# A change to a kernel

A Trainium2 kernel in Tile. Each change is traced through the code before it is run; then its result is given, and at the end why.

## The inputs

From the reference program:

~~~python
D_MODEL = 1024
BATCH = 1
SEQ = 512
DEPTH = 2
DEC_BATCH = 1
DEC_SEQ = 256
PAST_LEN = 128
GRID_W = 64
HEAD_DIM = 64
D_FF = 2752
NORM_EPS = 1e-6
ROPE_THETA = 10000.0
Q_BLOCK = 128
NA_HEADS = 8
NA_WIN_ROWS = 8
NA_WIN_COLS = 16
MLA_HEADS = 8
MLA_Q_RANK = 384
MLA_KV_RANK = 256
MLA_NOPE_DIM = 64
MLA_ROPE_DIM = 32
MLA_V_DIM = 64
GQA_HEADS = 16
GQA_KV_HEADS = 4
N_EVEN = (DEPTH + 1) // 2
N_ODD = DEPTH // 2
NA_WIDTH = NA_HEADS * HEAD_DIM
AB_IN_WIDTH = 3 * NA_WIDTH + MLA_Q_RANK + MLA_KV_RANK + MLA_ROPE_DIM
AB_OUT_WIDTH = NA_WIDTH + MLA_HEADS * MLA_V_DIM
C_OUT_WIDTH = GQA_HEADS * HEAD_DIM
C_IN_WIDTH = C_OUT_WIDTH + 2 * GQA_KV_HEADS * HEAD_DIM
kernel_name = "hybrid_grid_encoder_na_mla_gqa"
_drawn_inputs = setup_inputs
def setup_inputs(seed: int = 0) -> dict:
    key = jax.random.key(seed)
    ks = jax.random.split(key, 24)
    def dense(k, shape, fan_in):
        return jax.random.normal(k, shape, jnp.float32) * (fan_in ** -0.5)
    def gain(k, shape):
        return 1.0 + 0.02 * jax.random.normal(k, shape, jnp.float32)
    return {
        "x_prompt": jax.random.normal(ks[0], (BATCH, SEQ, D_MODEL), jnp.float32),
        "x_sample": jax.random.normal(ks[1], (DEC_BATCH, DEC_SEQ, D_MODEL), jnp.float32),
        "norm_ffn1": gain(ks[2], (DEPTH, D_MODEL)),
        "ffn1_wg": dense(ks[3], (DEPTH, D_MODEL, D_FF), D_MODEL),
        "ffn1_wu": dense(ks[4], (DEPTH, D_MODEL, D_FF), D_MODEL),
        "ffn1_wd": dense(ks[5], (DEPTH, D_FF, D_MODEL), D_FF),
        "norm_mix": gain(ks[6], (DEPTH, D_MODEL)),
        "ab_w_in": dense(ks[7], (N_EVEN, D_MODEL, AB_IN_WIDTH), D_MODEL),
        "ab_na_bias": 0.02 * jax.random.normal(ks[8], (N_EVEN, NA_HEADS, 2 * NA_WIN_ROWS - 1, 2 * NA_WIN_COLS - 1), jnp.float32),
        "ab_q_norm": gain(ks[9], (N_EVEN, MLA_Q_RANK)),
        "ab_w_uq": dense(ks[10], (N_EVEN, MLA_Q_RANK, MLA_HEADS * (MLA_NOPE_DIM + MLA_ROPE_DIM)), MLA_Q_RANK),
        "ab_kv_norm": gain(ks[11], (N_EVEN, MLA_KV_RANK)),
        "ab_w_ukv": dense(ks[12], (N_EVEN, MLA_KV_RANK, MLA_HEADS * (MLA_NOPE_DIM + MLA_V_DIM)), MLA_KV_RANK),
        "ab_w_out": dense(ks[13], (N_EVEN, AB_OUT_WIDTH, D_MODEL), AB_OUT_WIDTH),
        "c_w_in": dense(ks[14], (N_ODD, D_MODEL, C_IN_WIDTH), D_MODEL),
        "c_q_norm": gain(ks[15], (N_ODD, HEAD_DIM)),
        "c_k_norm": gain(ks[16], (N_ODD, HEAD_DIM)),
        "c_w_out": dense(ks[17], (N_ODD, C_OUT_WIDTH, D_MODEL), C_OUT_WIDTH),
        "norm_ffn2": gain(ks[18], (DEPTH, D_MODEL)),
        "ffn2_wg": dense(ks[19], (DEPTH, D_MODEL, D_FF), D_MODEL),
        "ffn2_wu": dense(ks[20], (DEPTH, D_MODEL, D_FF), D_MODEL),
        "ffn2_wd": dense(ks[21], (DEPTH, D_FF, D_MODEL), D_FF),
        "final_norm": gain(ks[22], (D_MODEL,)),
    }
def setup_inputs(seed=0):
    import zlib
    import numpy as np
    out = dict(_drawn_inputs(seed))
    spreads = {}
    factors = {'norm_ffn1': 4.479,
     'norm_mix': 8.0,
     'ab_na_bias': 8.0,
     'ab_q_norm': 8.0,
     'ab_kv_norm': 8.0,
     'c_q_norm': 8.0,
     'c_k_norm': 8.0,
     'norm_ffn2': 5.111,
     'final_norm': 2.825}
    for name, (base, spread) in spreads.items():
        noise = np.random.default_rng([zlib.crc32(name.encode()), seed]).standard_normal(out[name].shape)
        drawn = base * np.exp(spread * noise) if base else spread * noise
        out[name] = __import__('jax').numpy.asarray(drawn.astype(out[name].dtype))
    for name, factor in factors.items():
        out[name] = (out[name] * factor).astype(out[name].dtype)
    return out
~~~

## The kernel

This version passes the check below. Parts that the changes do not touch are left out, as marked.

~~~python
from collections import deque
from contextlib import ExitStack
import numpy as np
import concourse.bass as bass
import concourse.tile as tile
from concourse import mybir
from concourse.masks import make_identity
F32 = mybir.dt.float32
F32R = mybir.dt.float32r
AF = mybir.ActivationFunctionType
ALU = mybir.AluOpType
AX = mybir.AxisListType
E = mybir.EngineType
NOSYNC = mybir.DependencyInfo(mybir.DependencyClass.NoSync, mybir.DependencyReason.DATA)
P = 128
D = 1024
KT = D // P
DFF = 2752
NP_, NS = 512, 256
T = NP_ + NS
# ... lines 21 to 23 left out
HD = 64
NAH, MH, GH, GKV = 8, 8, 16, 4
QR, KVR, ROPE = 384, 256, 32
MD = HD + ROPE
BP, BS = 63, 127
TH = T // 2
HALVES = (slice(0, TH), slice(TH, T))
NEG = -1e30
def f32(ap):
    return ap.bitcast(F32)
# ... lines 34 to 47 left out
        self.k, self.pool, self.tag, self.bufs = k, pool, tag, bufs
        self.todo, self.raw, self.ready = deque(), deque(), deque()
# ... lines 50 to 52 left out
    def entry(self, load, prepare):
        self.todo.append((load, prepare))
    def fetch(self, n):
        while len(self.raw) < n and len(self.raw) < len(self.todo):
            self.raw.append(self.todo[len(self.raw)][0]())
# ... lines 58 to 61 left out
    def get(self, ahead=0):
        self.prefetch(1 + ahead)
        return self.ready.popleft()
# ... lines 65 to 88 left out
class Kernel:
    def __init__(self, tc, ctx, I):
        self.tc, self.nc, self.ctx, self.I = tc, tc.nc, ctx, I
        nc = self.nc
        self.const = ctx.enter_context(tc.tile_pool(name="const", bufs=1))
        self.dram = ctx.enter_context(tc.tile_pool(name="dram", bufs=1, space=bass.MemoryType.DRAM))
# ... lines 95 to 107 left out
        self.wp = ctx.enter_context(tc.tile_pool(name="w", bufs=3))
        self.gu = Weights(self, self.wp, "gu", 4)
# ... lines 110 to 112 left out
    def pool(self, name, bufs=1, side="left", **kw):
        return self.tc.tile_pool(name=name, bufs=bufs, side=side, reuse_waits="tile", **kw)
    def psum_pool(self, name, bufs=1):
        return self.tc.tile_pool(name=name, bufs=bufs, space=bass.MemoryType.PSUM, reuse_waits="tile")
    def other(self):
        return "left" if self.side == "right" else "right"
    def load_weight(self, parts, rows, n):
        raw = self.wp.tile([P, 1024], F32, tag="raw", name="raw")
        for view, src in parts(raw):
            self.nc.sync.dma_start(out=view, in_=src)
        return raw
    def split_weight(self, pool, tag, bufs, raw, rows, n):
        nc = self.nc
        hi = pool.tile([P, 1024], F32R, tag=tag + "h", name=tag + "h", bufs=bufs)
        lo = pool.tile([P, 1024], F32R, tag=tag + "l", name=tag + "l", bufs=bufs)
# ... lines 128 to 132 left out
        nc.scalar.copy(out=h, in_=r)
# ... lines 134 to 142 left out
    def open_next(self, kind, first=False):
        self.hpool = ExitStack()
        p = self.hpool.enter_context(self.pool("hp", side=self.side))
        if kind == "f":
            self.comb = {n: [p.tile([P, KT // 2, TH], F32R, name=f"{n}{q}") for q in "hl"] for n in ("b11", "b21")}
# ... lines 148 to 151 left out
    def open_x(self, first=False):
# ... lines 153 to 156 left out
        self.ss = p.tile([P, T], F32, name="ss")
# ... lines 158 to 160 left out
    def load_x(self, src, psum, stage, gain):
        nc = self.nc
        raws, g = [], None
# ... lines 164 to 171 left out
        for i, raw in enumerate(raws):
            c = slice(i * P, (i + 1) * P)
            for half in range(2):
                ps = psum.tile([P, 512], F32, tag="ps", name="ps")
# ... lines 176 to 186 left out
                self.norm_half(0, psum.tile([P, 512], F32, tag="ps", name="ps"), g)
# ... lines 188 to 193 left out
    def raw_stats(self, stage, raw, i):
        if i == 0:
            self.ms = self.const.tile([P, TT], F32, tag="ms", name="ms", bufs=2)
        sq = stage.tile([P, D], F32, name="xsq")
        self.nc.scalar.activation(out=sq, in_=raw, func=AF.Square, accum_out=self.ms[:, i:i + 1])
    def rstd(self, ms, a=0, b=TT, src=None):
        nc = self.nc
        nc.vector.tensor_scalar(out=ms[:, a:b], in0=ms[:, a:b] if src is None else src, scalar1=1.0 / D, scalar2=EPS, op0=ALU.mult, op1=ALU.add)
        nc.gpsimd.tensor_tensor(out=self.rc[:, a:b], in0=ms[:, a:b], in1=self.expo[:, a:b], op=ALU.pow)
    def spread(self, j, gain, q):
        nc = self.nc
        x, h, l = (t[:, j, HALVES[q]] for t in (self.x, self.h, self.l))
        nc.scalar.activation(out=h, in_=x, func=AF.Copy, scale=gain[:, j:j + 1])
        nc.vector.scalar_tensor_tensor(out=l, in0=x, scalar=gain[:, j:j + 1], in1=f32(h), op0=ALU.mult, op1=ALU.subtract)
        self.square(j, q)
    def square(self, j, q):
        nc = self.nc
        c = HALVES[q]
        if j == 0:
            nc.scalar.activation(out=self.ss[:, c], in_=self.x[:, j, c], func=AF.Square)
# ... lines 214 to 221 stand in the diff
        nc = self.nc
        rr = self.rstd_rows(q, ps)
        x = self.xn[q]
        for j in range(KT):
            nc.vector.scalar_tensor_tensor(out=x[:, j], in0=self.x[:, j, HALVES[q]], scalar=gain[:, j:j + 1], in1=rr,
                                           op0=ALU.mult, op1=ALU.mult)
            if j % 2:
                n, m = f"b{j // 4 + 1}{q + 1}", j % 4
                hi, lo = (t[:, m - 1:m + 1] for t in self.comb[n])
                nc.scalar.copy(out=hi, in_=x[:, j - 1:j + 1])
                nc.vector.tensor_tensor(out=lo, in0=x[:, j - 1:j + 1], in1=f32(hi), op=ALU.subtract)
    def combine(self, n, out, a, b):
        nc = self.nc
        nc.vector.tensor_tensor(out=out, in0=a, in1=b, op=ALU.subtract)
        hi, lo = self.comb[n]
        nc.scalar.copy(out=hi, in_=out)
        nc.vector.tensor_tensor(out=lo, in0=out, in1=f32(hi), op=ALU.subtract)
    def rstd_cols(self, ps, tiles=range(TT), exact=True):
# ... lines 240 to 242 left out
            sh = self.xp.tile([P, T], F32R, tag="sq", name="ssh", bufs=2)
            sl = self.xp.tile([P, T], F32R, tag="sq", name="ssl", bufs=2)
# ... lines 245 to 255 left out
    def rstd_rows(self, q, ps):
# ... lines 257 to 262 left out
        nc.vector.tensor_tensor(out=rl, in0=rc, in1=f32(rh), op=ALU.subtract)
        ident = self.ident.rearrange("p (o c) -> p o c", o=1).broadcast_to([P, n, P])
        for m, r in enumerate((rh, rl)):
            d = self.xp.tile([P, n, P], F32R, tag="sq", name="diag", bufs=2)
            nc.vector.tensor_tensor(out=d, in0=ident, in1=f32(r).rearrange("p (t o) -> p t o", o=1).broadcast_to([P, n, P]), op=ALU.mult)
            nc.tensor.matmul(ps[:, :TH], self.onesr, d.rearrange("p t c -> p (t c)"), start=m == 0, stop=m == 1)
        return ps[:, :TH]
    def gains(self, name, row):
        g = self.const.tile([P, KT], F32, name=f"g_{name}_{row}")
        with self.nc.allow_non_contiguous_dma(reason="a small vector onto partitions"):
            self.nc.sync.dma_start(out=g, in_=self.I[name][row].rearrange("(j p) -> p j", p=P))
        return g
    NS = 20
# ... lines 276 to 281 stand in the diff
        cols = lambda w, t: w.rearrange("(k p) f -> p k f", p=P)[:, :, t * P:(t + 1) * P]
        def both(raw, ws=(wg, wu)):
            r = raw.rearrange("p (k s c) -> p k s c", k=KT, s=2)
            return [(r[:, :, s, :], w.rearrange("(k p) f -> p k f", p=P)[:, :, nf * P:]) for s, w in enumerate(ws)]
        whole = lambda src: lambda raw: [(raw.rearrange("p (k c) -> p k c", k=KT), src)]
        for w in (wg, wu):
            self.gu.plan(whole(cols(w, self.NS)), P, 1024)
        self.gu.plan(both, P, 1024)
        for t in range(self.NS):
            self.plan_up(F, t, [whole(cols(w, t)) for w in (wg, wu)])
        F.tq = [self.dram.tile([7, P, 2, TH], F32, name=f"tq{n}_{q}") for q in range(self.NS // 4)]
        F.rest = [self.dram.tile([P, T], F32, name=f"rest{n}_{q}") for q in range(2)]
        F.wd = wd
        for i in self.DOWN:
            if i == 0:
                self.plan_rest(wd)
                continue
            for q in range(self.NS // 4):
# ... lines 300 to 329 stand in the diff
    def load_block(self, tile, F, q, a, b):
        for m, src in enumerate(self.down_block(F.wd, q, a, b)):
            self.nc.sync.dma_start(out=tile[:, 512 * m:512 * m + 512], in_=src)
        return tile
    def plan_down(self, F, i, q):
        nc = self.nc
        tt = nc.vector.tensor_tensor
        new = lambda: self.wp.tile([P, 1024], F32, tag="raw", name="raw")
        def stash(which, a, b):
            t = F.stash.tile([P, 1024], F32, name=f"{which}{q}")
# ... lines 340 to 356 stand in the diff
            def load():
                if q < 2:
                    stash("A", 1, 1)
# ... lines 360 to 374 stand in the diff
        self.gu.plan(lambda raw: [(raw[:64, :], wd[a + P:, :]), (raw[64:, :], wd[a + P:, :])], P, -64)
    def mm3h(self, out, wh, wl, xh, xl, start, stop, more=False):
        nc = self.nc
        pairs = [(wh, xh), (wh, xl)] + ([(wl, xh)] if wl is not None else [])
        for n, (w, x) in enumerate(pairs):
            mm = nc.tensor.matmul(out, w, x, start=start and n == 0, stop=stop and n == len(pairs) - 1, skip_group_check=more)
        self.last_mm = mm.ins
    def ffn(self, n, gain, kind, done, after, final, jobs):
# ... lines 383 to 388 stand in the diff
            with ExitStack() as cb:
                p = cb.enter_context(self.pool("combb", side=other))
                for m in ("b22", "t1", "t2", "t3"):
                    self.comb[m] = [p.tile([P, KT // 2, TH], F32R, name=f"{m}{q}") for q in "hl"]
                self.comb["b12"] = [p.tile([P, KT // 2, TH], F32R, tag=f"bt{q}", name=f"b12{q}") for q in "hl"]
                psp = cb.enter_context(self.psum_pool("fps", 8))
                self.ffn_up(F, p, psp, gain)
            self.hpool.close()
            if kind == "final":
                self.open_x()
                final = self.open_final(ctx, final)
            else:
                self.open_next(kind)
            self.ffn_down(F, ctx, done, after, final, jobs)
    def ffn_up(self, F, cpool, psp, gain):
        nc = self.nc
        x = self.xn
        psum = lambda: psp.tile([P, 512], F32, tag="ps", name="ps")
        comb = self.comb
        lo, hi = slice(0, KT // 2), slice(KT // 2, KT)
        us = [self.gu.get(2 - i) for i in range(3)]
        with ExitStack() as cx:
            ep = cx.enter_context(self.pool("rest", side=self.side))
            for q in range(2):
                half = lambda name: ep.tile([P, TH], F32, name=name)
                pss = []
                for i, (wh, wl) in enumerate(us):
                    ps = psum()
                    pss.append(ps)
                    for k in range(KT):
                        w = slice(k * P, (k + 1) * P)
                        bh, bl = (t[:, k % 4] for t in comb[f"b{k // 4 + 1}{q + 1}"])
# ... lines 421 to 426 left out
                nc.scalar.activation(out=g, in_=pss[0][:, :TH], func=AF.Silu)
                nc.vector.tensor_tensor(out=act, in0=pss[1][:, :TH], in1=g, op=ALU.mult)
                nc.sync.dma_start(out=F.rest[0][:, HALVES[q]], in_=act)
                g, act, u2 = half("rg2"), half("ract2"), half("ru2")
                nc.scalar.activation(out=g[:64], in_=pss[2][:64, :TH], func=AF.Silu)
                nc.vector.tensor_copy(out=u2[64:], in_=pss[2][64:, :TH])
                nc.scalar.copy(out=u2[:64], in_=u2[64:])
                nc.vector.tensor_tensor(out=act[:64], in0=g[:64], in1=u2[:64], op=ALU.mult)
                nc.sync.dma_start(out=F.rest[1][:64, HALVES[q]], in_=act[:64])
                if q == 0:
                    b = lambda i, j: x[j - 1][:, (lo, hi)[i - 1]]
# ... lines 438 to 440 left out
        comb["t4"] = [cpool.tile([P, KT // 2, TH], F32R, tag=f"bt{q}", name=f"t4{q}") for q in "hl"]
        self.combine("t4", x[0][:, hi], x[0][:, hi], x[1][:, hi])
        self.xpool.close()
# ... lines 444 to 497 stand in the diff
        tu = self.tu
        def load(src, n):
            t = ring.tile([P, T], F32, tag="traw", name="traw", bufs=2)
            if n == T:
                nc.sync.dma_start(out=t.rearrange("p (m c) -> p m c", m=2), in_=src)
            elif n > 0:
                nc.sync.dma_start(out=t[:, :n], in_=src)
            else:
                for a in (0, 64):
                    nc.sync.dma_start(out=t[a:a + 64, :-n], in_=src)
            return t
        def split(t, n):
            th = ring.tile([P, T], F32R, tag="th", name="th", bufs=2)
            tl = ring.tile([P, T], F32R, tag="tl", name="tl", bufs=2)
            nc.scalar.copy(out=th[:, :n], in_=t[:, :n])
            nc.vector.tensor_tensor(out=tl[:, :n], in0=t[:, :n], in1=f32(th[:, :n]), op=ALU.subtract)
            return th, tl
        rests = 0
        for i in self.DOWN + (0,):
            if i == 0:
# ... lines 518 to 520 left out
                tu.entry(lambda c=c: load(F.rest[1][:64, c], -TH), lambda t: split(t, TH))
            else:
                for q in range(self.NS // 4):
                    tu.entry(lambda i=i, q=q: load(F.tq[q][self.TROW[i]], T), lambda t: split(t, T))
    ADDS = {1: [(0, 0)], 4: [(1, 0)], 5: [(1, 1), (0, 1)], 2: [(0, 0)], 6: [(0, 1)], 7: [(1, 1), (1, 0)], 3: [(0, 1)]}
    def ffn_down(self, F, ctx, done, after, final, jobs):
        nc = self.nc
        gu, tu, x = self.gu, self.tu, self.x
        NQ = self.NS // 4
        F.stash = ctx.enter_context(self.pool("stash", side=self.other()))
        F.A, F.C = {}, {}
        misc = ctx.enter_context(self.pool("misc", side=self.other())).tile([P, T], F32, name="misc") if jobs else None
        psp = ctx.enter_context(self.psum_pool("dps", 2))
        new = lambda tag: psp.tile([P, 1024], F32, tag=tag, name=tag)
        for j in range(KT):
            nc.sync.dma_start(out=x[:, j], in_=self.xscr[j])
        def add(ps, js, c, w=TH, per=512):
            n = len(js)
            v = ps.rearrange("p (b c) -> p b c", c=per)[:, :n, :w]
            xs = x[:, js[0]:js[0] + n, c]
# ... lines 541 to 559 stand in the diff
                    c = slice(i * P - TH, i * P - TH + P)
                    for j in range(KT):
                        w, o = slice(j * P, (j + 1) * P), ps[:, j * P:(j + 1) * P]
                        self.mm3h(o, wh[:, w], wl[:, w], ah[:, c], al[:, c], True, False)
                        self.mm3h(o, sh[:, w], None, bh[:, c], bl[:, c], False, True)
                    add(ps, range(KT), slice(i * P, (i + 1) * P), P, P)
                    final(i, new("y"))
                return
            for j0 in range(0, KT, 2):
                ps = new("x")
                for j in (j0, j0 + 1):
                    w, o = slice(j * P, (j + 1) * P), ps[:, (j - j0) * 512:(j - j0) * 512 + TH]
                    self.mm3h(o, wh[:, w], wl[:, w], ah[:, :TH], al[:, :TH], True, False)
                    self.mm3h(o, sh[:, w], None, bh[:, :TH], bl[:, :TH], False, True)
                add(ps, (j0, j0 + 1), HALVES[q])
                if done is not None:
# ... lines 576 to 581 stand in the diff
                continue
            banks = chain if i in (1, 6, 7) else [new("y" if i == 3 else "x") for _ in range(2)]
            for q in product(i, banks, i not in (6, 7)):
                if i == 3:
                    if final is not None and q > 0 and q < 4:
# ... lines 587 to 594 stand in the diff
        p = ctx.enter_context(self.pool("fin", side=self.side))
        gb = p.tile([P, D], F32, name="gb")
        nc.sync.dma_start(out=gb, in_=self.I["final_norm"].rearrange("(o d) -> o d", o=1).broadcast_to([P, D]))
        ms = p.tile([P, TT], F32, name="fms")
        def leave(i, ps):
            for j in range(KT):
                nc.tensor.transpose(ps[:, j * P:(j + 1) * P], self.x[:, j, i * P:(i + 1) * P], self.ident)
            y = p.tile([P, D], F32, tag="y", name="y", bufs=3)
            sq = p.tile([P, D], F32, tag="ysq", name="ysq", bufs=2)
            nc.scalar.activation(out=sq, in_=ps, func=AF.Square, accum_out=ms[:, i:i + 1])
            self.rstd(ms, i, i + 1)
            nc.vector.tensor_tensor(out=y, in0=ps, in1=gb, op=ALU.mult)
            for c in (slice(0, 512), slice(512, 1024)):
# ... lines 608 to 622 left out
    def proj(self, i, us, n, out, k0=0, k1=KT):
        nc = self.nc
        s = slice(i * P, (i + 1) * P)
        for k in range(k0, k1):
            wh, wl = us[k // 4]
# ... lines 628 to 636 left out
        return self.pj.tile([P, 512], F32, tag=self.tq_tag, name="tq", bufs=1)
# ... lines 638 to 664 left out
    def proj_chunks(self, groups, age, first=False):
        for group in groups:
            us = {}
            for pair in range(3):
                for c, (n, post, key) in enumerate(group):
# ... lines 670 to 686 left out
                    if first:
                        first = False
# ... lines 689 to 698 left out
    def attention(self, heads, fill, rate, poll, lead=6, pbufs=9, late=False, start_fill=1400):
        nc = self.nc
        pool = self.ap_
        of = pool.tile([P, T], F32, name="of")
        S = [(i, n) for i, h in enumerate(heads) for n in range(h.ns)]
        TS = [(i, n) for i, h in enumerate(heads) for n in range(h.ns)]
        st, uses, outs = {}, {}, {}
        self.sums = sums = {}
# ... lines 707 to 731 left out
        def s_step():
# ... lines 733 to 746 left out
            src = ps
            if bias is not None:
                for a, b, bt in bias:
                    nc.vector.tensor_tensor(out=pt[:, a:b], in0=ps[:, a:b], in1=bt, op=ALU.add)
                src = pt
# ... lines 752 to 808 left out
        def leave(h, o, moves):
            k, half = divmod(h.slot, 2)
            mine, its = slice(half * HD, half * HD + HD), slice((1 - half) * HD, (1 - half) * HD + HD)
            if not late and k not in sums:
                sums[k] = pool.tile([P, T], F32, tag="osum", name="osum", bufs=2)
# ... lines 814 to 843 left out
    def bias_tables(self, n, misc):
# ... lines 845 to 847 left out
        raw = misc[:rows * NAH, :cells]
        for r in range(rows):
            d = nc.sync.dma_start(out=raw[r * NAH:(r + 1) * NAH],
                                  in_=self.I["ab_na_bias"][0][:, 7 - r:7 - r + rows].rearrange("h a c -> h (a c)"))
            self.after_product(d)
# ... lines 853 to 858 stand in the diff
            nc.scalar.copy(out=tv[:, pad + a:pad + a + m], in_=rv[:, a:a + m])
            d = self.dram.tile([rows, NAH, ln, w * rows], F32, name=f"nbd_{name}{w}")
            nc.sync.dma_start(out=d.rearrange("r h l x -> (r h) l x"),
                              in_=t[:, o:o + w * rows].rearrange("q (o x) -> q o x", o=1).broadcast_to([rows * NAH, ln, w * rows]))
            self.nb.append(d)
    def rope_tables(self, misc):
# ... lines 865 to 867 left out
        tab, out = (self.xp.tile([P, T], F32, tag="sq", name="tab", bufs=2).rearrange("p (t s d) -> p t s d", t=TT, s=2)
                    for _ in range(2))
        g = misc[:, :2 * HD].rearrange("p (m d) -> p m d", m=2)
        gs = misc[:, 2 * HD:6 * HD].rearrange("p (m s d) -> p m s d", m=2, s=2)
# ... lines 872 to 877 stand in the diff
        nc.vector.tensor_copy(out=gs[:, :, 1, H2:], in_=g[:, :, :H2])
        for m, o in enumerate((out, tab)):
            nc.gpsimd.tensor_tensor(out=o, in0=tab, in1=gs[:, m].rearrange("p (o s) d -> p o s d", o=1)
                                    .broadcast_to([P, TT, 2, HD]), op=ALU.mult)
# ... lines 882 to 884 left out
    def load_bias(self, head):
# ... lines 886 to 892 left out
        for out, src in ((b[:, 0], win(p, PR, BP, 16, 31 - 8, 16, 256)),
# ... lines 894 to 913 left out
    def post_qk(self, u):
        nc = self.nc
        def post(pair, v):
# ... lines 917 to 919 left out
            for t in range(2):
                i = 2 * pair + t
                hl = self.npr.tile([P, 4, 4, HD], F32R, tag="hl", name="hl", bufs=2)
# ... lines 923 to 958 left out
    def latent_chunks(self, M):
        nc = self.nc
        for c in range(2):
            us = [self.gu.get() for _ in range(3)]
            for i in range(TT):
# ... lines 964 to 966 left out
                first = c == 0 and i < 2
# ... lines 968 to 1011 left out
    def split_v(self, hi, lo, i, v):
        nc = self.nc
        src = v.rearrange("p (a d) -> p a d", d=HD)
# ... lines 1015 to 1078 left out
            self.rstd_cols(p.tile([P, 512], F32, name="st"))
        self.xpool.close()
    def out_operand(self, fill, order, bufs, bounce=True):
        nc = self.nc
        self.ot = ExitStack()
        S = Obj()
        S.pool, S.done, S.todo, S.split, S.late, S.polls = None, set(), list(order), deque(), deque(), 0
# ... lines 1086 to 1097 left out
        def split(tail=False):
            _, k, t = S.split.popleft()
            eng = nc.vector if tail else nc.gpsimd
            s, r = t[:, 0], t[:, 1]
            eng.tensor_tensor(out=s, in0=s, in1=r, op=ALU.add)
            if S.pool is not None:
                nc.scalar.copy(out=self.o[:, k, 1], in_=s)
                eng.tensor_tensor(out=self.o[:, k, 0], in0=s, in1=f32(self.o[:, k, 1]), op=ALU.subtract)
                return
            nc.scalar.copy(out=r.bitcast(F32R), in_=s)
            eng.tensor_tensor(out=s.bitcast(F32R), in0=s, in1=r, op=ALU.subtract)
            nc.sync.dma_start(out=self.oscr[k], in_=t)
            S.late.append(k)
# ... lines 1111 to 1147 left out
        self.lq, self.clock, self.flip, self.held, self.spare_banks = deque(), 0, 0, 0, False
# ... lines 1149 to 1203 left out
    def open_mla(self, M, ctx, side):
# ... lines 1205 to 1207 left out
        NQ, NKV = QR // P, KVR // P
# ... lines 1209 to 1219 left out
        def prep(i):
            c = self.cat[:, i]
            cn = mp.tile([P, QR + KVR], F32, tag="cn", name="cn", bufs=1)
            s = mp.tile([P, 4], F32, tag="cs", name="cs", bufs=3)
            nc.scalar.activation(out=cn[:, :QR], in_=c[:, :QR], func=AF.Square, accum_out=s[:, 0:1])
            nc.scalar.activation(out=cn[:, QR:], in_=c[:, QR:QR + KVR], func=AF.Square, accum_out=s[:, 1:2])
            nc.vector.tensor_scalar(out=s[:, 0:1], in0=s[:, 0:1], scalar1=1.0 / QR, scalar2=EPS, op0=ALU.mult, op1=ALU.add)
            nc.vector.tensor_scalar(out=s[:, 1:2], in0=s[:, 1:2], scalar1=1.0 / KVR, scalar2=EPS, op0=ALU.mult, op1=ALU.add)
            nc.gpsimd.tensor_tensor(out=s[:, 2:4], in0=s[:, 0:2], in1=self.expo[:, 0:2], op=ALU.pow)
            nc.gpsimd.tensor_scalar(out=s[:, 2:3], in0=s[:, 2:3], scalar1=float(MD ** -0.5), scalar2=1.0, op0=ALU.mult, op1=ALU.mult)
            for m, (a, b) in enumerate(((0, QR), (QR, QR + KVR))):
                nc.vector.scalar_tensor_tensor(out=c[:, a:b], in0=c[:, a:b], scalar=s[:, 2 + m:3 + m], in1=gb[:, a:b],
                                               op0=ALU.mult, op1=ALU.mult)
            x = c[:, QR + KVR:]
            r = mp.tile([P, 2, ROPE], F32, tag="krt", name="krt", bufs=2)
            self.rotate(r[:, 0], r[:, 1], x, rope[:, i, 0], rope[:, i, 1], H2)
            nc.vector.tensor_tensor(out=r[:, 0], in0=r[:, 0], in1=r[:, 1], op=ALU.add)
            nc.vector.tensor_copy(out=kr[:, i, 0], in_=r[:, 0])
            nc.vector.tensor_tensor(out=kr[:, i, 1], in0=r[:, 0], in1=f32(kr[:, i, 0]), op=ALU.subtract)
            def transposes():
                tok = slice(i * P, (i + 1) * P)
                for a, b in ((0, NQ), (NQ, NQ + NKV)):
                    ps = gps.tile([P, 512], F32, tag="gt", name="gc", bufs=2)
                    for m in range(a, b):
                        nc.tensor.transpose(ps[:, (m - a) * P:(m - a + 1) * P], c[:, m * P:(m + 1) * P], self.ident)
                    pv = ps.rearrange("p (m t) -> p m t", t=P)[:, :b - a]
                    nc.scalar.copy(out=cth[:, a:b, tok], in_=pv)
                    nc.vector.tensor_tensor(out=ctl[:, a:b, tok], in0=pv, in1=f32(cth[:, a:b, tok]), op=ALU.subtract)
                    yield 330
            self.later(transposes())
        M.prep = prep
# ... lines 1251 to 1266 left out
        def product(out, us, n, per, base, count, tok):
            for m in range(count):
                wh, wl = us[m // per]
                c = slice((m % per) * n, (m % per + 1) * n)
                for a, w, first, last in ((cth, wh, m == 0, False), (cth, wl, False, False), (ctl, wh, False, m == count - 1)):
                    mm = nc.tensor.matmul(out, a[:, base + m, tok], w[:, c], start=first, stop=last)
                yield 500
            M.end = mm.ins
# ... lines 1275 to 1346 left out
    def mixer_gqa(self):
# ... lines 1348 to 1350 left out
        self.lq, self.clock, self.flip, self.held, self.spare_banks = deque(), 0, 0, 0, True
        H2 = HD // 2
        order = list(range(KT))
        with ExitStack() as ps, ExitStack() as ctx:
            self.pj = ps.enter_context(self.psum_pool("pj"))
            S = Obj()
# ... lines 1357 to 1412 left out
                            hl = gp.tile([P, 4, 4, HD], F32R, tag="hl", name="hlk", bufs=2)
# ... lines 1414 to 1419 left out
                        hl = gp.tile([P, 2, 4, 2, HD], F32R, tag="hl", name="hlq", bufs=2)
# ... lines 1421 to 1469 left out
            def head(h):
                class Head:
                    need = ("q", h // 4)
                    slot, ns = h, 5
                    def load(self):
# ... lines 1475 to 1495 left out
    def out_proj(self, order):
# ... lines 1497 to 1499 left out
        with self.psum_pool("ops", 4) as psp:
            new = lambda: psp.tile([P, 1024], F32, tag="ps", name="ps")
# ... lines 1502 to 1509 left out
            def add(j, q, ps):
                c = HALVES[q]
                nc.vector.tensor_tensor(out=self.x[:, j, c], in0=ps, in1=self.x[:, j, c], op=ALU.add)
                self.done(j, q)
# ... lines 1514 to 1541 left out
def network(tc, I, O, stages):
    with ExitStack() as ctx:
        k = Kernel(tc, ctx, I)
        k.F = {}
# ... lines 1546 to 1565 left out
        def after_for(n):
            def f(step, psum):
                if step == 0:
                    k.rstd_cols(psum(), range(TT // 2), exact=False)
                elif step == 1:
                    k.norm_half(0, psum(), gain[n])
            return f if stages[n][0] == "f" else None
        def view(dram, n, t):
# ... lines 1574 to 1576 left out
        def final(i):
            return view(O["y_prompt"], NP_, i) if i < NP_ // P else view(O["y_sample"], NS, i - NP_ // P)
        def first(i):
            return view(I["x_prompt"], NP_, i) if i < NP_ // P else view(I["x_sample"], NS, i - NP_ // P)
        with k.psum_pool("lps", 4) as psp, k.pool("load", side=k.other()) as stage:
            g = lambda kind, name, l: k.gains("norm_" + name if kind == "f" else "norm_mix", l)
# ... lines 1583 to 1589 stand in the diff
        if any(s[0] == "c" for s in stages):
            jobs += [k.rope_tables]
        k.has_rc = True
        for n, (kind, name, l) in enumerate(stages):
            last = n + 1 == len(stages)
            k.done = None if last else done_for(n + 1)
            k.after = None if last else after_for(n + 1)
            if kind == "f":
                k.ffn(n, gain[n], "final" if last else stages[n + 1][0], k.done, k.after, final if last else None, jobs)
                jobs = []
            elif kind == "ab":
# ... lines 1601 to 1615 left out
    arrays, I, O = {}, {}, {}
# ... lines 1617 to 1620 left out
        I[name] = nc.dram_tensor(f"in_{name}_dram", a.shape, mybir.dt.from_np(a.dtype), kind="ExternalInput").ap()
# ... lines 1622 to 1627 left out
~~~

## The check

Each version is built for the chip and then run in the instruction-level simulator with its race detector on. The run must end, and the outputs must be finite and agree with the reference within bounds. A version can fail by a data race, a semaphore race, a deadlock, NaN or inf, wrong values, a read of memory that it has not written, or a refusal by the build. The simulator fills memory that was never written with NaN and refuses most reads of bytes that still belong to an earlier tile. Tile gives a tile its slot at its first write; tiles of one tag take their slots in the order in which the code first writes them, while other ready work may be reordered; a deadlock over slots is found when the kernel is built.

## Change 1, to the kernel above

~~~diff
--- before.py
+++ after.py
@@ -214,8 +214,7 @@
         else:
             sq = self.xp.tile([P, T], F32, tag="sq", name="sq", bufs=2)
             nc.scalar.activation(out=sq[:, c], in_=self.x[:, j, c], func=AF.Square)
-            eng = nc.vector if j == KT - 1 else nc.gpsimd
-            eng.tensor_tensor(out=self.ss[:, c], in0=self.ss[:, c], in1=sq[:, c], op=ALU.add)
+            nc.vector.tensor_tensor(out=self.ss[:, c], in0=self.ss[:, c], in1=sq[:, c], op=ALU.add)
     def spill(self, j, q):
         self.nc.sync.dma_start(out=self.xscr[j][:, HALVES[q]], in_=self.x[:, j, HALVES[q]])
     def norm_half(self, q, ps, gain):
@@ -276,6 +275,12 @@
     OPS = {1: "b11", 2: "b21", 3: "b22", 4: "t4", 5: "t1", 6: "t2", 7: "t3"}
     def split(self, raw, n=1024):
         return self.split_weight(self.wp, "gu", 4, raw, P, n)
+    def split_high(self, raw, pool=None, tag="gu", bufs=4, n=1024):
+        hi, lo = ((pool or self.wp).tile([P, n], F32R, tag=tag + q, name=tag + q, bufs=bufs) for q in "hl")
+        self.nc.scalar.copy(out=hi, in_=raw)
+        return hi, lo
+    def split_low(self, raw, u):
+        self.nc.vector.tensor_tensor(out=u[1], in0=raw, in1=f32(u[0]), op=ALU.subtract)
     def plan_ffn(self, n, wg, wu, wd):
         nf = DFF // P
         F = self.F[n] = Obj()
@@ -300,30 +305,15 @@
                 self.plan_down(F, i, q)
         self.plan_rest(wd)
     def plan_up(self, F, t, views):
-        nc = self.nc
-        st = []
-        def sums():
-            g, u = st
-            H = 512
-            tt = nc.vector.tensor_tensor
-            tt(out=u[:, H:], in0=u[:, :H], in1=u[:, H:], op=ALU.add)
-            tt(out=u[:, :H], in0=g[:, :H], in1=u[:, :H], op=ALU.subtract)
-            tt(out=g[:, :H], in0=u[:, H:], in1=g[:, :H], op=ALU.subtract)
-            tt(out=g[:, H:], in0=g[:, H:], in1=g[:, :H], op=ALU.subtract)
-            return self.split(g)
         def load():
             g = self.load_weight(views[0], P, 1024)
             if t == 0:
-                st.extend((g, self.load_weight(views[1], P, 1024)))
-                return
+                return g, self.load_weight(views[1], P, 1024)
             u = F.evac.tile([P, 1024], F32, tag="rawu", name="rawu", bufs=2)
             for view, src in views[1](u):
-                nc.sync.dma_start(out=view, in_=src)
-            st.extend((g, u))
-        self.gu.entry(load, lambda _: self.split(st[0]))
-        self.gu.entry(lambda: None, lambda _: self.split(st[1][:, 512:], 512))
-        self.gu.entry(lambda: None, lambda _: sums())
-        self.gu.entry(lambda: None, lambda _: self.split(st[1]))
+                self.nc.sync.dma_start(out=view, in_=src)
+            return g, u
+        self.gu.entry(load, lambda raw: raw)
     DOWN = (1, 4, 5, 2, 6, 7, 0, 3)
     def down_block(self, wd, q, a, b):
         return [wd[(4 * q + 2 * m + b - 1) * P:(4 * q + 2 * m + b) * P, 512 * (a - 1):512 * a] for m in range(2)]
@@ -340,17 +330,20 @@
             getattr(F, which)[q] = self.load_block(t, F, q, a, b)
             return t
         def s1(raw):
-            A, C = F.A[q], F.C[q]
-            tt(out=C, in0=raw, in1=C, op=ALU.add)
-            u = self.split(C)
-            tt(out=C, in0=C, in1=A, op=ALU.subtract)
-            tt(out=A, in0=A, in1=raw, op=ALU.subtract)
-            return u
+            tt(out=F.C[q], in0=raw, in1=F.C[q], op=ALU.add)
+            return self.split(F.C[q])
+        def s2(_):
+            tt(out=F.C[q], in0=F.C[q], in1=F.A[q], op=ALU.subtract)
+            return self.split(F.C[q])
+        def s3(raw):
+            tt(out=raw, in0=F.A[q], in1=raw, op=ALU.subtract)
+            return self.split(raw)
         def s4(raw):
             tt(out=raw, in0=raw, in1=F.C[q], op=ALU.subtract)
             return self.split(raw)
+        block = lambda a, b: lambda: self.load_block(new(), F, q, a, b)
         if i == 1 and q < 2:
-            self.gu.entry(lambda: self.load_block(new(), F, q, 1, 1), self.split)
+            self.gu.entry(block(1, 1), self.split)
         elif i == 1:
             self.gu.entry(lambda: stash("A", 1, 1), self.split)
         elif i == 4:
@@ -360,15 +353,15 @@
                 return stash("C", 2, 2)
             self.gu.entry(load, self.split)
         elif i == 5:
-            self.gu.entry(lambda: self.load_block(new(), F, q, 2, 1), s1)
+            self.gu.entry(block(2, 1), s1)
         elif i == 2:
-            self.gu.entry(lambda: self.load_block(new(), F, q, 1, 2), self.split)
+            self.gu.entry(block(1, 2), self.split)
         elif i == 6:
-            self.gu.entry(lambda: F.C[q], self.split)
+            self.gu.entry(lambda: None, s2)
         elif i == 7:
-            self.gu.entry(lambda: F.A[q], self.split)
+            self.gu.entry(block(2, 1), s3)
         else:
-            self.gu.entry(lambda: self.load_block(new(), F, q, 1, 2), s4)
+            self.gu.entry(block(1, 2), s4)
     def plan_rest(self, wd):
         a = self.NS * P
         self.gu.plan(lambda raw: [(raw, wd[a:a + P, :])], P, 1024)
@@ -383,6 +376,7 @@
         F = self.F[n]
         other = self.other()
         with ExitStack() as ctx:
+            ctx.enter_context(self.tc.manual_schedule(engines={E.PE, E.DVE, E.Activation}))
             ring = ctx.enter_context(self.pool("ring", side=other))
             self.tu = Weights(self, ring, "t", 2)
             self.plan_acts(F, ring)
@@ -444,54 +438,122 @@
         with ExitStack() as cx:
             ep = F.evac = cx.enter_context(self.pool("evac", side=self.side))
             tt = nc.vector.tensor_tensor
-            prev = None
-            for t in range(self.NS):
-                def product(i, unit, o, ps, first=True):
-                    wh, wl = unit
-                    bh, bl = comb[self.OPS[i]]
-                    for k in range(KT // 2):
-                        w = slice(o + k * P, o + (k + 1) * P)
-                        self.mm3h(ps[:, :TH], wh[:, w], wl[:, w], bh[:, k], bl[:, k], first and k == 0, k == KT // 2 - 1, not first)
-                def copy(ps, name):
-                    c = ep.tile([P, TH], F32, tag=name, name=name, bufs=2)
-                    nc.scalar.copy(out=c, in_=ps[:, :TH])
-                    return c
+            H = 512
+            raws = {}
+            U = {}
+            def prep(t, n):
+                if t >= self.NS:
+                    return
+                if n == 0:
+                    raws[t] = self.gu.get()
+                    self.gu.fetch(1)
+                g, u = raws[t]
+                sub = lambda out, a, b: tt(out=out, in0=a, in1=b, op=ALU.subtract)
+                if n == 0:
+                    U[t, "a"] = self.split_high(g)
+                elif n == 1:
+                    self.split_low(g, U[t, "a"])
+                elif n == 2:
+                    U[t, "d"] = self.split_high(u[:, H:], ep, "gd", 2, H) if t else self.split_high(u[:, H:], n=H)
+                elif n == 3:
+                    self.split_low(u[:, H:], U[t, "d"])
+                elif n == 4:
+                    tt(out=u[:, H:], in0=u[:, :H], in1=u[:, H:], op=ALU.add)
+                elif n == 5:
+                    sub(u[:, :H], g[:, :H], u[:, :H])
+                elif n == 6:
+                    sub(g[:, :H], u[:, H:], g[:, :H])
+                elif n == 7:
+                    sub(g[:, H:], g[:, H:], g[:, :H])
+                elif n == 8:
+                    U[t, "c"] = self.split_high(g)
+                elif n == 9:
+                    self.split_low(g, U[t, "c"])
+                elif n == 10:
+                    U[t, "b"] = self.split_high(u)
+                elif n == 11:
+                    self.split_low(u, U[t, "b"])
+            def product(i, unit, o, ps, first=True):
+                wh, wl = unit
+                bh, bl = comb[self.OPS[i]]
+                for k in range(KT // 2):
+                    w = slice(o + k * P, o + (k + 1) * P)
+                    self.mm3h(ps[:, :TH], wh[:, w], wl[:, w], bh[:, k], bl[:, k], first and k == 0, k == KT // 2 - 1, not first)
+            def copy(ps, name):
+                c = ep.tile([P, TH], F32, tag=name, name=name, bufs=2)
+                nc.scalar.copy(out=c, in_=ps[:, :TH])
+                return c
+            acts = {}
+            def act_up(t, y, g):
+                acts[t] = act = ep.tile([P, 2, TH], F32, tag="act", name="act", bufs=3)
+                tt(out=act[:, 0], in0=y[:, :TH], in1=g[:, :TH], op=ALU.mult)
+            def act_gate(t, c22, g):
+                tt(out=acts[t][:, 1], in0=c22, in1=g[:, TH:], op=ALU.mult)
+                if t % 2 == 0:
+                    nc.sync.dma_start(out=F.tq[t // 4][0][:, t // 2 % 2], in_=acts[t][:, 0])
+                else:
+                    nc.sync.dma_start(out=F.tq[t // 4][1:3, :, t // 2 % 2].rearrange("i p c -> p i c"), in_=acts[t])
+            def sums(t, n):
+                if t < 1 or t % 2 == 0:
+                    return
+                b1, b2 = acts[t - 1], acts[t]
+                if n == 0:
+                    acts["s"] = ep.tile([P, 4, TH], F32, tag="tl", name="tl", bufs=2)
+                tl = acts["s"]
+                a, b = ((b1[:, 1], b1[:, 0]), (b2[:, 1], tl[:, 0]), (b2[:, 1], b1[:, 1]), (b2[:, 0], tl[:, 1]))[n]
+                tt(out=tl[:, n], in0=a, in1=b, op=ALU.subtract)
+                if n == 3:
+                    nc.sync.dma_start(out=F.tq[t // 4][3:7, :, t // 2 % 2].rearrange("i p c -> p i c"), in_=tl)
+            for n in range(9):
+                prep(0, n)
+            last = None
+            for t in range(self.NS + 1):
+                if t == self.NS:
+                    act_up(t - 1, *last[:2])
+                    act_gate(t - 1, *last[1:][::-1])
+                    for n in range(4):
+                        sums(t - 1, n)
+                    break
                 y, b, c = psum(), psum(), psum()
                 g = ep.tile([P, T], F32, tag="g", name="g", bufs=2)
-                act = ep.tile([P, 2, TH], F32, tag="act", name="act", bufs=3)
-                ua = self.gu.get(2)
-                product(1, ua, 0, y)
+                if last:
+                    act_up(t - 1, *last[:2])
+                    act_gate(t - 1, *last[1:][::-1])
+                prep(t, 9)
+                prep(t, 10)
+                product(1, U[t, "a"], 0, y)
                 a1 = copy(y, "a1")
-                ud = self.gu.get(2)
-                product(2, ua, 512, b)
+                prep(t, 11)
+                sums(t - 1, 0)
+                product(2, U[t, "a"], H, b)
                 tt(out=g[:, :TH], in0=b[:, :TH], in1=a1, op=ALU.add)
-                uc = self.gu.get(2)
-                product(6, uc, 0, y, False)
+                prep(t + 1, 0)
+                prep(t + 1, 1)
+                prep(t + 1, 2)
+                sums(t - 1, 1)
+                product(6, U[t, "c"], 0, y, False)
                 u2 = copy(y, "u2")
-                ub = self.gu.get(2)
-                product(5, ub, 512, c)
+                prep(t + 1, 3)
+                prep(t + 1, 4)
+                sums(t - 1, 2)
+                product(5, U[t, "b"], H, c)
                 p5 = copy(c, "p5")
-                product(7, ub, 0, y, False)
+                prep(t + 1, 5)
+                prep(t + 1, 6)
+                sums(t - 1, 3)
+                product(7, U[t, "b"], 0, y, False)
                 c22 = ep.tile([P, TH], F32, tag="c22", name="c22", bufs=2)
                 tt(out=c22, in0=y[:, :TH], in1=p5, op=ALU.add)
-                product(3, uc, 512, c, False)
+                prep(t + 1, 7)
+                product(3, U[t, "c"], H, c, False)
+                if t:
+                    prep(t + 1, 8)
                 tt(out=g[:, TH:], in0=c[:, :TH], in1=u2, op=ALU.add)
                 nc.scalar.activation(out=g, in_=g, func=AF.Silu)
-                product(4, ud, 0, y, False)
-                tt(out=act[:, 0], in0=y[:, :TH], in1=g[:, :TH], op=ALU.mult)
-                tt(out=act[:, 1], in0=c22, in1=g[:, TH:], op=ALU.mult)
-                q, m = t // 4, t // 2 % 2
-                if t % 2 == 0:
-                    nc.sync.dma_start(out=F.tq[q][0][:, m], in_=act[:, 0])
-                    prev = act
-                    continue
-                tl = ep.tile([P, 4, TH], F32, tag="tl", name="tl", bufs=2)
-                tt(out=tl[:, 0], in0=prev[:, 1], in1=prev[:, 0], op=ALU.subtract)
-                tt(out=tl[:, 1], in0=act[:, 1], in1=tl[:, 0], op=ALU.subtract)
-                tt(out=tl[:, 2], in0=act[:, 1], in1=prev[:, 1], op=ALU.subtract)
-                tt(out=tl[:, 3], in0=act[:, 0], in1=tl[:, 1], op=ALU.subtract)
-                nc.sync.dma_start(out=F.tq[q][1:3, :, m].rearrange("i p c -> p i c"), in_=act)
-                nc.sync.dma_start(out=F.tq[q][3:7, :, m].rearrange("i p c -> p i c"), in_=tl)
+                product(4, U[t, "d"], 0, y, False)
+                if not t:
+                    prep(t + 1, 8)
+                last = y, g, c22
     TROW = {1: 0, 2: 1, 3: 2, 5: 3, 6: 4, 7: 5, 4: 6}
     def plan_acts(self, F, ring):
         nc = self.nc
@@ -541,19 +603,19 @@
             nc.vector.scalar_tensor_tensor(out=xs, in0=v, scalar=0.5, in1=xs, op0=ALU.mult, op1=ALU.add)
         def product(i, banks, first):
             for q in range(NQ):
-                (wh, wl), (th, tl) = gu.get(2), tu.get(1)
+                (th, tl), (wh, wl) = tu.get(1), gu.get(2)
                 for j in range(4):
                     out = banks[j // 2][:, j % 2 * 512:j % 2 * 512 + TH]
                     for m in range(2):
                         w, c = slice(512 * m + P * j, 512 * m + P * j + P), slice(TH * m, TH * m + TH)
                         self.mm3h(out, wh[:, w], wl[:, w], th[:, c], tl[:, c], first and q + m == 0, q + m == NQ, not first)
+                    if q + 1 == NQ and j % 2:
+                        for r, c in self.ADDS[i]:
+                            add(banks[j // 2], [4 * r + j - 1, 4 * r + j], HALVES[c])
                 yield q
-            for b, ps in enumerate(banks):
-                for r, c in self.ADDS[i]:
-                    add(ps, [4 * r + 2 * b, 4 * r + 2 * b + 1], HALVES[c])
         def rest(q):
             (wh, wl), (sh, _) = gu.get(1), gu.get(1)
-            (ah, al), (bh, bl) = tu.get(1), tu.get(1)
+            (ah, al), (bh, bl) = tu.get(1), tu.get(0)
             if q and final is not None:
                 for i in range(TT // 2, TT):
                     ps = new("x")
@@ -576,6 +638,7 @@
                     done(j0, q)
                     done(j0 + 1, q)
         chain = [new("y") for _ in range(2)]
+        running = None
         for i in self.DOWN:
             if i == 0:
                 rest(0)
@@ -587,8 +650,12 @@
                         final(q - 1, new("x"))
                     elif after is not None:
                         after(q, lambda: new("x"))
-                elif jobs and q == 4:
-                    jobs.pop(0)(misc)
+                elif jobs and q % 2 == 0:
+                    if running is None:
+                        running = jobs[0](misc)
+                    if next(running, True):
+                        running = None
+                        jobs.pop(0)
         rest(1)
     def open_final(self, ctx, out):
         nc = self.nc
@@ -853,6 +920,7 @@
         rv = raw.rearrange("q (a c) -> q c a", a=rows)
         t = self.xp.tile([P, T], F32, tag="sq", name="nb", bufs=2)[:rows * NAH]
         self.after_product(nc.gpsimd.memset(t[:, :width * rows], NEG))
+        yield
         for w, ln, o in ((width, lanes, 0), (31, 8, width * rows)):
             a, m, pad = (0, 31, 0) if o else (7, 16, (w - 31) // 2)
             tv = t[:, o:o + w * rows].rearrange("q (c k) -> q c k", k=rows)
@@ -872,6 +940,7 @@
         self.after_product(nc.sync.dma_start(out=tab, in_=self.I["rope_c"]))
         for m, name in enumerate(("c_q_norm", "c_k_norm")):
             self.after_product(nc.sync.dma_start(out=g[:, m], in_=self.I[name].broadcast_to([P, HD])))
+        yield
         nc.vector.tensor_scalar(out=g[:, 0], in0=g[:, 0], scalar1=0.125, scalar2=None, op0=ALU.mult)
         nc.vector.tensor_copy(out=gs[:, :, 0], in_=g)
         nc.vector.tensor_copy(out=gs[:, :, 1, :H2], in_=g[:, :, H2:])
@@ -1583,7 +1652,7 @@
             with tc.manual_schedule(engines={E.PE, E.DVE, E.Activation}):
                 gain = [k.load_x(first, psp, stage, lambda: g(*stages[0]))]
             gain += [g(*s) for s in stages[1:]]
-            k.gu.fetch(3)
+            k.gu.fetch(2)
         k.nb, jobs = [], []
         if any(s[0] == "ab" for s in stages):
             jobs += [lambda m: k.bias_tables(0, m), lambda m: k.bias_tables(1, m)]
~~~

### Trace

1. The hunks in order.
- `square`: the `ss` add always runs on `nc.vector`.
- `split_high`/`split_low`: tiles under tags `guh`/`gul`, or tags given by the caller.
- `plan_up`: one entry per t instead of four, returning raw `(g, u)`.
- `plan_down`: s1 to s3; i=7 reloads block (2,1) into tag `raw`.
- `ffn`: program order for PE, DVE and Activation.
- `ffn_up`: preparation spread over steps 0 to 11; the end of block t moves into trip t+1; new tags `gdh`/`gdl`.
- `ffn_down`: tu before gu, earlier adds, `tu.get(0)` in `rest`.
- Jobs become generators, stepped at even q; `gu.fetch(3)` becomes `fetch(2)`.

2. `square`. `ss` and `sq` are F32 SBUF tiles, both starting at partition 0. The last j already ran on DVE, and both operands are tile-tracked. Legal.

3. Fixed program order brings a deadlock question: does any tile's first write need a slot whose old tile is still read later in the text? For `guh` the order is us0, us1, us2, a0, d0, c0, b0, a1, c1, b1, a2, ... with 4 slots.
- d0, c0 and b0 follow the three `us` units, whose matmuls are earlier in the text.
- a1 takes a0's slot. `prep(t + 1, 0)` stands after `product(2, U[t, "a"], H, b)`, the last reader of a0.
- c1 takes b0's slot, last read by product 7 of trip 0. Trip 0 delays it by `if not t:` to after `product(4, U[t, "d"], 0, y, False)`.
- b1 (`prep(1,10)`, trip 1) takes c0's, last read by product 3 of trip 0.
- From there a2 takes d0's and later a(t+1) takes c(t-1)'s, c(t+1) takes a(t)'s and b(t+1) takes b(t)'s. In trip 1, c2 is written after product 3, and a1 ended at product 2.

`gul` is first written in the same order (steps 1, 3, 9, 11), each no earlier than its high half. In trip 19 every `prep(20, n)` returns. No cycle.

4. `gdh`/`gdl`, bufs 2, hold d1, d2, d3, ... d3 is written in trip 2 and d1 was last read by product 4 of trip 1. d0's 512-wide tile lies in a `guh` slot sized for 1024, and product 4 indexes from 0 to 511. Closed.

5. Raw loads. Does any load use `F.evac` before it is set? Entry 0 uses only `load_weight`; entry 1 is fetched by `prep(0,0)`, after `ep = F.evac`. `rawu` has 2 buffers: u3 is fetched by `prep(2,0)` in trip 1, and u1's last reader `prep(1,11)` is earlier in that trip. g2 is fetched at `prep(1,0)`, after g0's last reader `prep(0,9)`. In trip 18, `prep(19,0)` fetches the first down entry, `block(1, 1)`, which needs no `F.stash`. The body of `prefetch` is left out.

6. Arithmetic of the up block. Steps 0 to 3 split g and the right half of u before steps 4 to 7 overwrite them. Steps 4 to 7 are the four old sums in the old order. Products 1, 2, 6, 5, 7, 3, 4 take units a, a, c, b, b, c, d at offsets 0, 512, 0, 512, 0, 512, 0, as before. c's low half (step 9) precedes product 6; b's (step 11) precedes product 5.

7. The delayed end. `last = y, g, c22`, so `act_up(t - 1, *last[:2])` gets y and g, and `last[1:][::-1]` gives c22, g, matching `act_gate(t, c22, g)`. The branch t = 20 finishes t = 19 with all four sums. `sums` uses the old pairs, and n=1 and n=3 read rows written by n=0 and n=1. `act` has 3 buffers and two are live while `sums` runs. `g` has 2: g(t) replaces g(t-2), last read in trip t-1. PSUM has 8 one-bank tiles; y(t-1) and the three of trip t are four. DRAM rows 0, 1:3 and 3:7 are all written. Closed.

8. Down algebra. s1 leaves C+raw, s2 subtracts A, s3 makes A minus a fresh copy of the same block (2,1), s4 subtracts C from its block. The old code gave the same four operands. In `DOWN`, s1 (i=5) precedes s2 (i=6), which precedes s4 (i=3), and A is no longer overwritten. `F.A` is stashed at i=1 or i=4 for every q.

9. Slots in `ffn_down`. `gu.get(2)` leaves three prepared units; the newest takes the slot of a unit two products back. `tu.get(1)` prepares n+1 in the slot of n-1, whose matmuls are already written. In `rest`, would a second `tu.get(1)` prepare a third tile over the first before its matmuls? Yes, and `tu.get(0)` avoids exactly that. In `rest`, gu holds two units plus one ahead, within 4. Closed.

10. Early adds. At q=4, j=1 finishes `banks[0]` and adds rows 4r, 4r+1; j=3 adds 4r+2, 4r+3. The old b gave the same rows. `c` is overwritten by the `ADDS` loop but reassigned before each matmul. Each tile is two banks, so the DVE read and PE's next writes lie in different banks; the Trainium skill's PSUM page counts collisions per bank and quadrant.

11. Jobs. Does the `sq` tile held across `yield` meet another `sq` user? With the one printed yield per job, three jobs take six steps: i=1 at q=0,2,4 and i=4 at q=0,2,4. `done` and `after`, which use `sq`, come only from `rest(0)` on. `next(running, True)` returns None at the yield and True at the end, so a job is popped only when finished. `misc` is rewritten by the next job only after the last reader. The job's DMAs depend on earlier matmuls, so an ACT copy waiting on them cannot close a cycle.

12. Space, evac phase, bytes per partition: w 45056, ring 18432, combb 61440, hp 24576, evac 48128 + 8192 = 56320. The sum is 205824, against about 212992 (the Trainium skill's SBUF page gives ≈208 KiB usable). About 7 KiB remains for `const`, whose full list is left out; its printed members are gain tiles of 32 bytes and small statistics, beside identity-sized tiles. No overflow is shown.

13. Weighing. The riskiest new access is c1's write into b0's slot in fixed order, placed by `if not t:` after product 4, with b0 last read by product 7; next is the second `tu` get in `rest`, closed by `tu.get(0)`. Residual doubt lies in the space margin and the unseen `prefetch`. The forecast is that the version passes.

Verdict before the run: it passes the check (chance of passing: 80 in 100).

### Result

The version passed the check.

## Why change 1 passed

A near version deadlocked:

~~~text
DeadlockException: Deadlock detected!
Tile th_4418 (needed by I-4420, InstTensorCopy from kernel.py::574) is waiting for a slot of tag 'th' (without tag= or offset=, a tile's tag is its name) of pool 'ring' (bufs=2); all of that tag's slots are held by th_4362, th_4412.
Tile traw_4564 (needed by I-4565, InstDMACopy from kernel.py::564) is waiting for a slot of tag 'traw' (without tag= or offset=, a tile's tag is its name) of pool 'ring' (bufs=2); all of that tag's slots are held by traw_4416, traw_4518.
[cut]
~~~

From that version to this one:

~~~diff
--- before.py
+++ after.py
@@ -616,5 +616,5 @@
         def rest(q):
             (wh, wl), (sh, _) = gu.get(1), gu.get(1)
-            (ah, al), (bh, bl) = tu.get(1), tu.get(1)
+            (ah, al), (bh, bl) = tu.get(1), tu.get(0)
             if q and final is not None:
                 for i in range(TT // 2, TT):
~~~

It could most easily have broken in `rest`, where `th` has two slots and DVE and Activation now run in program order. The last product's `tu.get(1)` has already prepared the first rest operand. In `rest(0)` the first `tu.get(1)` prepares the second. `tu.get(0)` then only pops it, so no third split precedes the rest matmuls. The next product's `tu.get(1)` prepares the refills, after those matmuls and their `add` calls.

The near version's second `tu.get(1)` prepared a third tile there. Its message shows `th_4418`, needed by an `InstTensorCopy`, waiting while `th_4362` and `th_4412` hold both slots: likely the two rest operands. The message does not print the rest of the cycle. Likely the DVE subtract of that third split stands ahead of every `add`. PE gets two `x` tiles, and the third pair of `for j0 in range(0, KT, 2)` needs an `add` to free one, so the first operand's matmuls never finish. The waiting `traw_4564` likely follows from this.

The deciding rule, first writes per tag in code order and build-time slot deadlocks, comes from the stated check and the message; the fixed order comes from the `manual_schedule` line.

On a chip. No chip run of this version is shown, and a pass in the simulator leaves that open.

The trace in hindsight. The forecast was right. Step 9 decided it: it asks whether a second `tu.get(1)` would prepare a third tile before the first one's matmuls, and names `tu.get(0)` as the guard. It does not follow the cycle through DVE order and the `x` tiles. Recounting confirms the six job steps in step 11 and the 205824 bytes in step 12. The pass settles the space margin left open by the unprinted `const` members. Step 5 rested on the left-out body of `prefetch`, as did step 9's slot counts; step 11 relied on the left-out body of `after_product`. Step 13 ranked c1's slot first and this get second; the near run shows the second one failing, while the c1 alternative was not run.

To carry over. When a change fixes the program order of the engines that prepare and consume double-buffered tiles, count the tiles prepared ahead at each `get` against `bufs`. Check that no refill stands in that order before work its slot's release depends on, including the PSUM evacuations.
